# A change to a kernel

A Trainium2 kernel in Tile for eight cores. Each change is traced through the code before it is run; then its result is given, and at the end why.

## The inputs

From the reference program:

~~~python
D_MODEL = 1024
BATCH = 1
SEQ = 512
DEPTH = 2
GRID_W = 64
CTX_LEN = 256
CHUNK = 128
A_GROUPS = 4
A_W = D_MODEL // 2
A_GROUP_DIM = A_W // A_GROUPS
B_HEAD_DIM = 64
B_W = D_MODEL // 2
B_HEADS = B_W // B_HEAD_DIM
WIN_H = 8
WIN_W = 16
MIX_IN = 2 * A_W + 3 * B_W
MIX_OUT = A_W + B_W
CONV_K = 31
CONV_W = D_MODEL
FFN = 4 * D_MODEL
N_EVEN = (DEPTH + 1) // 2
N_ODD = DEPTH // 2
EPS = 1e-6
NEG = -1e30
kernel_name = "hybrid_gmlp_natten_conformer_dit"
_drawn_inputs = setup_float32
def setup_float32(seed: int = 0) -> dict:
    key = jax.random.key(0)
    ks = jax.random.split(key, 24)
    f32 = jnp.float32
    nrm = lambda k, shape, s: jax.random.normal(k, shape, f32) * s
    D = D_MODEL
    return {
        "x": nrm(ks[0], (BATCH, SEQ, D), 1.0),
        "c": nrm(ks[1], (BATCH, D), 1.0),
        "ctx": nrm(ks[2], (BATCH, CTX_LEN, D), 1.0),
        "c_ctx": nrm(ks[3], (D,), 1.0),
        "w_mod": nrm(ks[4], (DEPTH, D, 6 * D), 0.5 * D ** -0.5),
        "b_mod": nrm(ks[5], (DEPTH, 6 * D), 0.02),
        "norm_g": 1.0 + nrm(ks[6], (DEPTH, 2, D), 0.05),
        "w_in": nrm(ks[7], (N_EVEN, D, MIX_IN), D ** -0.5),
        "w_out": nrm(ks[8], (N_EVEN, MIX_OUT, D), MIX_OUT ** -0.5),
        "ln_v_g": 1.0 + nrm(ks[9], (N_EVEN, A_W), 0.05),
        "w_sp": nrm(ks[10], (N_EVEN, A_GROUPS, CHUNK, CHUNK), CHUNK ** -0.5),
        "b_sp": 1.0 + nrm(ks[11], (N_EVEN, A_GROUPS, CHUNK), 0.1),
        "rpb": nrm(ks[12], (N_EVEN, B_HEADS, 2 * WIN_H - 1, 2 * WIN_W - 1), 0.1),
        "w_pw1": nrm(ks[13], (N_ODD, D, 2 * CONV_W), D ** -0.5),
        "b_pw1": nrm(ks[14], (N_ODD, 2 * CONV_W), 0.02),
        "w_dw": nrm(ks[15], (N_ODD, CONV_K, CONV_W), CONV_K ** -0.5),
        "b_dw": nrm(ks[16], (N_ODD, CONV_W), 0.02),
        "ln_c_g": 1.0 + nrm(ks[17], (N_ODD, CONV_W), 0.05),
        "ln_c_b": nrm(ks[18], (N_ODD, CONV_W), 0.02),
        "w_pw2": nrm(ks[19], (N_ODD, CONV_W, D), CONV_W ** -0.5),
        "b_pw2": nrm(ks[20], (N_ODD, D), 0.02),
        "w_ff1": nrm(ks[21], (DEPTH, D, FFN), D ** -0.5),
        "w_ff2": nrm(ks[22], (DEPTH, FFN, D), FFN ** -0.5),
        "final_g": 1.0 + nrm(ks[23], (D,), 0.05),
    }
def setup_float32(seed=0):
    import zlib
    import numpy as np
    out = dict(_drawn_inputs(seed))
    spreads = {}
    factors = {'ctx': 129.424,
     'ln_v_g': 7.194,
     'b_sp': 3.472,
     'rpb': 52.464,
     'b_pw1': 8.0,
     'b_dw': 8.0,
     'ln_c_g': 6.062,
     'ln_c_b': 28.23,
     'b_pw2': 8.0,
     'c_ctx': 8.0}
    for name, (base, spread) in spreads.items():
        noise = np.random.default_rng([zlib.crc32(name.encode()), seed]).standard_normal(out[name].shape)
        drawn = base * np.exp(spread * noise) if base else spread * noise
        out[name] = __import__('jax').numpy.asarray(drawn.astype(out[name].dtype))
    for name, factor in factors.items():
        out[name] = (out[name] * factor).astype(out[name].dtype)
    return out
def setup_inputs():
    return {k: jnp.asarray(v).astype(jnp.bfloat16) for k, v in setup_float32(0).items()}
~~~

## The kernel

This version passes the check below. Parts that the changes do not touch are left out, as marked.

~~~python
import numpy as np
import ml_dtypes
import concourse.tile as tile
from concourse import bass, mybir
F32 = mybir.dt.float32
BF = mybir.dt.bfloat16
ACT = mybir.ActivationFunctionType
OP = mybir.AluOpType
AX = mybir.AxisListType
ALL = ("core_a", "core_b", "hbm")
PAIR = ("core_a", "core_b")
EPS = 1e-6
# ... lines 13 to 30 left out
    bf = ml_dtypes.bfloat16
    ident = np.eye(128)
    oh = np.zeros((128, 64))
# ... lines 34 to 37 left out
    sel = np.zeros((128, 256))
# ... lines 39 to 53 left out
def kernel(tc: tile.TileContext, ins: dict, outs: list) -> None:
    nc = tc.nc
    out = outs[0]
    consts_d = nc.inline_tensor(_constants(), name="own_consts")
    from contextlib import ExitStack
    with ExitStack() as es:
# ... lines 60 to 66 left out
        LNEXP, TANH, GELU = "natural_log_exp_and_others", "exp_and_others", "gelu_apprx_tanh_and_others"
        def table(name):
            act.preload_act_table_set(name)
        def T(shape, dt, name, tag=None):
            return wp.tile(shape, dt, name=name, tag=tag or name, bufs=1)
        def R(shape, dt, name, bufs):
            return wp.tile(shape, dt, name=name, tag=name, bufs=bufs)
        def acc(name):
            return ps.tile([128, 512], F32, name=name, tag="acc", bufs=4)
        def sml(name):
            return ps.tile([128, 512], F32, name=name, tag="sml", bufs=2)
        def tps(name, dt=F32):
            return ps.tile([128, 512 if dt == F32 else 1024], dt, name=name, tag="tps", bufs=2)
        def gate(load, after):
            tc.add_manual_dep(
                load.ins, after.ins.name,
                mybir.DependencyInfo(mybir.DependencyClass.Sync, mybir.DependencyReason.DATA),
                reason="load window",
            )
        r_e0 = T([128, 8, 32], F32, "r_e0")
        r_e1 = T([128, 8, 32], F32, "r_e1")
        r_e2 = T([128, 8, 48], F32, "r_e2")
        r_hx = [T([128, 4, 8, 64], BF, f"r_hx{i}") for i in range(2)]
        r_hc = T([128, 8, 8, 32], BF, "r_hc")
        r_mix = [T([128, 8, 32], BF, f"r_mix{i}") for i in range(2)]
# ... lines 92 to 94 left out
        r_cv = [T([128, 8, 32], BF, f"r_cv{i}") for i in range(2)]
        r_fin = [r_x[i][:].rearrange("p r k t -> p r (k t)") for i in range(2)]
        shared = [r_e0, r_e1, r_e2, r_hc, *r_hx, *r_mix, *r_x, *r_r, *r_rs, *r_cv]
        cst = T([128, 1216], BF, "cst")
        cT = T([128, 2], BF, "cT")
        xrow = T([96, 1024], BF, "xrow")
        stA = T([128, 128], BF, "stA")
        stB = T([66, 128], BF, "stB")
        wm = [T([128, 6144], BF, f"wm{l}") for l in range(2)]
        wi = T([128, 8, 6, 64], BF, "wi")
        rpb = T([15, 31], BF, "rpb")
        wsp = T([128, 128], BF, "wsp")
        bsp = T([64, 128], BF, "bsp")
        lnv = T([64, 1], BF, "lnv")
        wo = T([128, 8, 1024], BF, "wo", "wo")
# ... lines 110 to 120 stand in the diff
        sync.dma_start(out=wm[0][:, 1024:2048], in_=ins["w_mod"][0, :, 1024:2048])
# ... lines 122 to 132 stand in the diff
        pool.dma_start(out=lnv[:], in_=ins["ln_v_g"][0].unsqueeze(1))
        ident = cst[:, 0:128]
        oh = cst[:, 128:192]
        sel = cst[:, 192:448]
        mask = cst[:, 448:1216].rearrange("p (v b r c) -> p v b r c", v=3, b=2, r=8)
        onesm = T([128, 128], BF, "onesm")
# ... lines 139 to 144 stand in the diff
        vt = T([128, 9, 128], BF, "vt")
        ypad = T([128, 542], BF, "ypad")
        dve.memset(qT[0:64, :, :, :], 0.0)
        dve.memset(kT[0:64, :, :], 0.0)
        dve.memset(kcT[0:64, :], 0.0)
        dve.memset(vt[:, :, 0:64], 0.0)
        dve.memset(ypad[:, 0:15], 0.0)
        dve.memset(ypad[:, 527:542], 0.0)
# ... lines 153 to 158 left out
        def exchange(dst, src, pattern, kind):
            sem = next(sems)
            inc = cc.remote_dma_broadcast_einops(dst, src, remote_sem=sem, **{kind: pattern})
            cc.wait_inc(sem, inc, acquire=[dst])
        def gather(dst, src):
            n = len(src.shape) - 1
            f = " ".join("abc"[:n])
            exchange(dst, src, f"R p {f} -> S p R {f}", "repeat")
        def scatter(dst, src):
            n = len(src.shape) - 2
            f = " ".join("abc"[:n])
            exchange(dst, src, f"R p S {f} -> S p R {f}", "rearrange")
        def rsqrt(dst, src, tmp):
            act.activation(tmp, src, ACT.Ln, bias=epsb[0 : tmp.shape[0], :])
            act.activation(dst, tmp, ACT.Exp, scale=-0.5)
        def bc_t(v, n=32):
            return v.unsqueeze(1).to_broadcast([128, 8, n])
        def bc_f(v, n=32):
            return v.unsqueeze(2).to_broadcast([128, 8, n])
        ce = T([128, 2], F32, "ce")
        act.activation(ce[:], cT[:], ACT.Exp, scale=-1.0)
        dve.tensor_scalar(ce[:], ce[:], 1.0, None, OP.add)
        cr = T([128, 2], F32, "cr")
# ... lines 182 to 204 stand in the diff
            pe.transpose(xTv[:, k, :], xn[:, k * 128 : (k + 1) * 128], ident[0:96, 0:96])
        vA_t = tps("vA_t", BF)
# ... lines 207 to 212 stand in the diff
            return mv[:, l * 48 + s * 8 : l * 48 + s * 8 + 8]
        def gain(name, scale, l, s):
            a = T([128, 8], F32, name)
# ... lines 216 to 221 stand in the diff
        dve.tensor_tensor(mv[:, 0:16], m0v[:, :, 0], vA[:, 0:16], OP.add)
# ... lines 223 to 231 stand in the diff
        dve.tensor_tensor(mc[:], m0v[:, :, 1], vA[:, 0:16], OP.add)
# ... lines 233 to 263 stand in the diff
            p = sml("bias_ps")
# ... lines 265 to 272 stand in the diff
            dve.tensor_tensor(
# ... lines 274 to 296 stand in the diff
        f1s = [ins["w_ff1"][l].rearrange("(k p) n -> p k n", p=128) for l in range(2)]
        f2s = [ins["w_ff2"][l].rearrange("(k p) n -> p k n", p=128) for l in range(2)]
        for q in range(2):
            for h in range(2):
                src = ins["w_out"][0, h * 512 + q * 256 : h * 512 + (q + 1) * 256, :].rearrange("(r p) f -> p r f", p=64)
                sync.dma_start(out=wo[h * 64 : (h + 1) * 64, 4 * q : 4 * q + 4, :], in_=src)
        for q in range(2):
            sync.dma_start(out=wf1[0][:, 4 * q : 4 * q + 4, :], in_=f1s[0][:, 4 * q : 4 * q + 4, :])
        uT = T([64, 512], BF, "uT")
        gg = T([128, 4, 128], F32, "gg")
        act.activation(uT[:], uq_ps[0:64, :], ACT.Gelu_apprx_tanh)
# ... lines 308 to 319 stand in the diff
                    g_ps[:, n * 128 : n * 128 + 128], r_hx[k // 4][:, k % 4, 2 * n : 2 * n + 2, :].rearrange("p a b -> p (a b)"),
# ... lines 321 to 331 stand in the diff
            vk4[:, :, 8:56].rearrange("p r (b c) -> p b r c", c=16),
# ... lines 333 to 339 stand in the diff
            s_ps.append(s)
            qb = qT[:, b, :, :].rearrange("p r c -> p (r c)")
            pe.matmul(s[:, 0:256], ident, bias[:, (0, 1, 1, 2)[b], :], start=True, stop=False, skip_group_check=True)
            for blk in range(2):
                pe.matmul(
                    s[:, blk * 128 : blk * 128 + 128], qb,
                    kT[:, :, kcs + 16 * blk : kcs + 16 * blk + 16], start=False, stop=(blk == 1),
# ... lines 347 to 353 stand in the diff
            rs = R([128, 1], F32, "rsum", 4)
# ... lines 355 to 369 stand in the diff
        def values(b):
            kcs = (0, 8, 24, 32)[b]
            vs = [starts.index(kcs), starts.index(kcs + 16), 7, 8]
# ... lines 373 to 381 stand in the diff
        v_ps = tps("v_ps", BF)
        vv = v_ps[:, 0:576].rearrange("p (j c) -> p j c", j=9)
# ... lines 384 to 414 stand in the diff
            bsp[:].unsqueeze(1).to_broadcast([64, 4, 128]), OP.mult, OP.add,
        )
        sgr = sg[:].rearrange("p n (a c) -> p (n a) c", c=64)
# ... lines 418 to 437 stand in the diff
            p = sml("fold_ps")
            for m in range(nm):
                for k in range(8):
                    pe.matmul(
                        p[:, m : m + 1], w[:, k, m * 128 : m * 128 + 128], sh[:, k : k + 1],
                        start=(k == 0), stop=(k == 7),
                    )
# ... lines 445 to 451 stand in the diff
            return b
        bf = [None, None]
        def project(w, src, name):
            ps2 = [tps(f"{name}a"), tps(f"{name}b")]
            for f in range(8):
                for k in range(8):
                    pe.matmul(
# ... lines 459 to 469 stand in the diff
            rt = R([128, 32], F32, "rt", 2)
# ... lines 471 to 492 stand in the diff
                rv = r_r[i][:].rearrange("p r t -> p (r t)")
                for m in range(4):
                    p = acc("ff1_ps")
                    for k in range(8):
                        mm = pe.matmul(
                            p[:, 0:256], wf1[l][:, k, m * 128 : m * 128 + 128], r_x[i][:, :, k, :],
                            start=(k == 0), stop=(k == 7),
                        )
                        if first is None:
                            first = mm
                            loads(first)
                    t = R([128, 256], F32, "ft", 2)
                    dve.tensor_tensor(t[:], p[:, 0:256], rv, OP.mult)
# ... lines 506 to 512 stand in the diff
                p = acc("ff2_ps")
                for m in range(4):
                    pe.matmul(
                        p[:, 0:256], wf2[l][:, m, f * 128 : f * 128 + 128], hid[i][:, m, :],
                        start=(m == 0), stop=(m == 3),
                    )
                pv = p[:, 0:256].rearrange("p (r t) -> p r t", t=32)
                if f % 2:
                    dve.tensor_scalar(snd[i][:, :, f, :], pv, g[:, f : f + 1], None, OP.mult)
                else:
                    act.activation(snd[i][:, :, f, :], pv, ACT.Copy, scale=g[:, f : f + 1])
            def summed(i):
                p = tps("rs_ps")
                for r in range(8):
                    pe.matmul(
                        p[:, 0:256], ident, r_rs[i][:, r].rearrange("p f t -> p (f t)"), start=(r == 0), stop=(r == 7)
                    )
# ... lines 530 to 602 stand in the diff
            for s in (1, 0):
                p = acc("pw1_ps")
# ... lines 605 to 641 stand in the diff
            for k in range(8):
                pe.matmul(st[:, 32:64], onesm[:], csq[:, k, :], start=(k == 0), stop=(k == 7))
            cm = R([128, 64], F32, "cm", 2)
# ... lines 645 to 706 stand in the diff
                pe.transpose(fo_ps[32 * g : 32 * g + 32, (k % 2) * 128 : (k % 2) * 128 + 128], yf[:, k, :], ident)
# ... lines 708 to 714 stand in the diff
~~~

## The check

Each version is built for the chip and then run in the instruction-level simulator with its race detector on. The run must end, and the outputs must be finite and agree with the reference within bounds. A version can fail by a data race, a semaphore race, a deadlock, NaN or inf, wrong values, a read of memory that it has not written, or a refusal by the build. The simulator fills memory that was never written with NaN and refuses most reads of bytes that still belong to an earlier tile. Tile gives a tile its slot at its first write; tiles of one tag take their slots in the order in which the code first writes them, while other ready work may be reordered; a deadlock over slots is found when the kernel is built. The race detector takes semaphore waits and drains, with what follows from them, as order. Queue order serves between TensorE's matmuls and transposes, except in the row-tile case below; on another engine it does not order a compute instruction's write after an earlier compute instruction's read, whatever the distance. It also counts as data races, when nothing orders them, two engines on one PSUM bank and 32-partition quadrant, reads included; two matmuls from different row tiles of one tiling mode into one bank and quadrant; and two Pool instructions in which different Q7 cores both read or both write the same 16 partitions, the cores being counted from each operand's start partition. A wait on an engine's compute instruction covers its earlier compute instructions. Most reads of SBUF or PSUM bytes last written under another tensor's name are refused, padding included.

## Change 1, to the kernel above

~~~diff
--- before.py
+++ after.py
@@ -110,11 +110,10 @@
         wf1 = [T([128, 8, 512], BF, "wf1_0"), None]
         wf2 = [T([128, 4, 1024], BF, "wf2_0"), None]
         wp1 = T([128, 8, 2, 128], BF, "wp1")
-        table(LNEXP)
         pid = sync.partition_id()
         pidx = pid + 1 - 2 * (pid % 2)
         sync.dma_start(out=cT[:, 0:1], in_=ins["c"][0].unsqueeze(1))
-        act.dma_start(out=cT[:, 1:2], in_=ins["c_ctx"][:].unsqueeze(1))
+        sync.dma_start(out=cT[:, 1:2], in_=ins["c_ctx"][:].unsqueeze(1))
         act.dma_start(out=xrow[0:64, :], in_=ins["x"][0])
         act.dma_start(out=xrow[64:96, :], in_=ins["ctx"][0])
         sync.dma_start(out=wm[0][:, 0:1024], in_=ins["w_mod"][0, :, 0:1024])
@@ -122,11 +121,23 @@
         act.dma_start(out=cst[:, 0:128], in_=consts_d[:, 0:128])
         sync.dma_start(out=stA[0:96, :], in_=ins["b_mod"][:, :].rearrange("l (t f) -> (l t) f", f=128))
         sync.dma_start(out=stA[96:128, :], in_=ins["norm_g"][:, :, :].rearrange("l s (t f) -> (l s t) f", f=128))
-        act.dma_start(out=cst[:, 128:1216], in_=consts_d[:, 128:1216])
+        act.dma_start(out=cst[:, 128:448], in_=consts_d[:, 128:448])
+        act.dma_start(out=cst[:, 448:1216], in_=consts_d[:, 448:1216])
+        table(LNEXP)
         win = ins["w_in"][0].rearrange("(k p) n -> p k n", p=128)
         for s, base in enumerate((0, 1024, 2048, 1536, 512)):
             sync.dma_start(out=wi[:, :, s, :], in_=win[:, :, bass.ds(pid * 64 + base, 64)])
         sync.dma_start(out=wi[:, :, 5, :], in_=win[:, :, bass.ds(pidx * 64 + 512, 64)])
+        v8 = lambda ap: ap.rearrange("o (t f) -> (o t) f", f=128)
+        sync.dma_start(out=stB[0:8, :], in_=ins["final_g"][:].rearrange("(t f) -> t f", f=128))
+        sync.dma_start(out=stB[8:16, :], in_=v8(ins["ln_c_g"][:, :]))
+        sync.dma_start(out=stB[16:24, :], in_=v8(ins["ln_c_b"][:, :]))
+        sync.dma_start(out=stB[24:32, :], in_=v8(ins["b_pw2"][:, :]))
+        sync.dma_start(out=stB[32:63, :], in_=ins["w_dw"][0])
+        sync.dma_start(out=stB[63:64, :], in_=ins["b_dw"][:, :])
+        sync.dma_start(
+            out=stB[64:66, :], in_=ins["b_pw1"][0].rearrange("(s f) -> s f", s=2)[:, bass.ds(pid * 128, 128)]
+        )
         pool.dma_start(out=rpb[:], in_=ins["rpb"][0, 0])
         pool.dma_start(out=wsp[:], in_=ins["w_sp"][0, 0])
         pool.dma_start(out=bsp[:], in_=ins["b_sp"][0, 0:1, :].broadcast_to([64, 128]))
@@ -139,6 +150,8 @@
         dve.memset(onesm[:], 1.0 / 1024)
         epsb = T([128, 1], F32, "epsb")
         dve.memset(epsb[:], EPS)
+        tb = T([128, 15, 48], BF, "tb")
+        dve.memset(tb[:], 0.0)
         qT = T([128, 4, 8, 16], BF, "qT")
         kT = T([128, 8, 64], BF, "kT")
         kcT = T([128, 256], BF, "kcT")
@@ -182,23 +195,29 @@
         dve.reciprocal(cr[:], ce[:])
         sc = T([128, 2], BF, "sc")
         dve.tensor_tensor(sc[:], cr[:], cT[:], OP.mult)
-        def mod_partial(l, t0, n, dst, cols):
-            p = acc("mod_ps")
-            pv = p[:, 0 : 2 * n].rearrange("p (n c) -> p n c", c=2)
+        def mod_mm(l, t0, n, p):
+            cols = 1 if t0 or l else 2
             for j in range(n):
                 t = t0 + j
-                pe.matmul(pv[:, j, :], wm[l][:, t * 128 : (t + 1) * 128], sc[:], start=True, stop=True)
-            dve.tensor_copy(dst, pv[:, :, 0:cols])
+                pe.matmul(
+                    p[:, cols * j : cols * j + cols], wm[l][:, t * 128 : (t + 1) * 128], sc[:, 0:cols], start=True, stop=True
+                )
         e0 = T([128, 16, 2], F32, "e0")
-        mod_partial(0, 0, 16, e0[:], 2)
+        e0_ps = acc("mod_ps")
+        mod_mm(0, 0, 16, e0_ps)
+        dve.tensor_copy(e0[:], e0_ps[:, 0:32].rearrange("p (n c) -> p n c", c=2))
         gather(r_e0[:], e0[:].rearrange("p n c -> p (n c)"))
         xsq = T([96, 1024], BF, "xsq", "rl0")
         ssq = T([96, 1], F32, "ssq")
         act.activation(xsq[:], xrow[:], ACT.Square, scale=1.0 / 32, accum_out=ssq[:])
         srs = T([96, 1], F32, "srs")
         rsqrt(srs[:], ssq[:], ssq[:])
+        rp_ps = tps("rp_ps", BF)
+        pe.transpose(rp_ps[0:31, 0:15], rpb[:], ident[0:15, 0:15])
         xn = T([96, 1024], BF, "xn")
         dve.tensor_scalar(xn[:], xrow[:], srs[:], None, OP.mult)
+        rpbT = T([31, 15], BF, "rpbT")
+        dve.tensor_copy(rpbT[:], rp_ps[0:31, 0:15])
         xT_ps = tps("xT_ps", BF)
         xTv = xT_ps[:, 0:768].rearrange("p (k t) -> p k t", k=8)
         for k in range(8):
@@ -207,6 +226,16 @@
         pe.transpose(vA_t[:, 0:128], stA[:], ident)
         vA = T([128, 128], F32, "vA")
         dve.tensor_copy(vA[:], vA_t[:, 0:128])
+        for j in range(2):
+            p = sml("tb_ps")
+            for i in range(24):
+                o = 24 * j + i
+                pe.matmul(p[0:16, i * 15 : i * 15 + 15], oh[0:31, 47 - o : 63 - o], rpbT[:], start=True, stop=True)
+            act.copy(tb[0:16, :, j * 24 : j * 24 + 24], p[0:16, 0:360].rearrange("p (c d) -> p d c", d=15))
+        x0_ps = tps("x0_ps", BF)
+        x0v = x0_ps[:, 0:512].rearrange("p (k t) -> p k t", k=8)
+        for k in range(8):
+            pe.transpose(x0v[:, k, :], xrow[0:64, k * 128 : (k + 1) * 128], ident[0:64, 0:64])
         mv = T([128, 96], F32, "mv")
         mc = T([128, 16], F32, "mc")
         def vec(l, s):
@@ -216,6 +245,11 @@
             o = 96 + l * 16 + s * 8
             dve.scalar_tensor_tensor(a[:], scale, 1.0, vA[:, o : o + 8], OP.add, OP.mult)
             return a
+        def affine(k, dst, src, scale, shift):
+            if k % 3 == 2:
+                act.activation(dst, src, ACT.Identity, bias=shift[:, k : k + 1], scale=scale[:, k : k + 1])
+            else:
+                dve.tensor_scalar(dst, src, scale[:, k : k + 1], shift[:, k : k + 1], OP.mult, OP.add)
         m0 = T([128, 32], F32, "m0")
         dve.tensor_reduce(m0[:], r_e0[:].rearrange("p r f -> p f r"), AX.X, OP.add)
         m0v = m0[:].rearrange("p (n c) -> p n c", c=2)
@@ -223,9 +257,7 @@
         ax = gain("ax", vec(0, 1), 0, 0)
         hx = T([128, 8, 64], BF, "hx")
         for k in range(8):
-            dve.tensor_scalar(
-                hx[:, k, :], xTv[:, k, 0:64], ax[:, k : k + 1], mv[:, k : k + 1], OP.mult, OP.add
-            )
+            affine(k, hx[:, k, :], xTv[:, k, 0:64], ax, mv)
             if k == 3:
                 exchange(r_hx[0][:], hx[:, 0:4, :], "R p k t -> S p k R t", "repeat")
         exchange(r_hx[1][:], hx[:, 4:8, :], "R p k t -> S p k R t", "repeat")
@@ -233,31 +265,12 @@
         ac = gain("ac", mc[:, 8:16], 0, 0)
         hc = T([128, 8, 32], BF, "hc")
         for k in range(8):
-            dve.tensor_scalar(
-                hc[:, k, :], xTv[:, k, 64:96], ac[:, k : k + 1], mc[:, k : k + 1], OP.mult, OP.add
-            )
+            affine(k, hc[:, k, :], xTv[:, k, 64:96], ac, mc)
         gather(r_hc[:], hc[:])
         table(GELU)
-        x0_ps = tps("x0_ps", BF)
-        x0v = x0_ps[:, 0:512].rearrange("p (k t) -> p k t", k=8)
-        for k in range(8):
-            pe.transpose(x0v[:, k, :], xrow[0:64, k * 128 : (k + 1) * 128], ident[0:64, 0:64])
         x0 = [T([128, 8, 32], F32, f"x0{i}", f"xA{i}") for i in range(2)]
         for i in range(2):
-            dve.tensor_copy(x0[i][:], x0v[:, :, 32 * i : 32 * i + 32])
-        rp_ps = tps("rp_ps", BF)
-        pe.transpose(rp_ps[0:31, 0:15], rpb[:], ident[0:15, 0:15])
-        rpbT = T([31, 15], BF, "rpbT")
-        dve.tensor_copy(rpbT[:], rp_ps[0:31, 0:15])
-        tb = T([16, 15, 48], BF, "tb")
-        for j in range(2):
-            p = sml("tb_ps")
-            for i in range(24):
-                o = 24 * j + i
-                pe.matmul(p[0:16, i * 15 : i * 15 + 15], oh[0:31, 47 - o : 63 - o], rpbT[:], start=True, stop=True)
-            dve.tensor_copy(
-                tb[:, :, j * 24 : j * 24 + 24], p[0:16, 0:360].rearrange("p (c d) -> p d c", d=15)
-            )
+            act.copy(x0[i][:], x0v[:, :, 32 * i : 32 * i + 32])
         bias = T([128, 3, 256], BF, "bias")
         def bias_table(v):
             o = (16, 8, 0)[v]
@@ -265,8 +278,7 @@
             for blk in range(2):
                 for qr in range(8):
                     pe.matmul(
-                        p[:, blk * 128 : blk * 128 + 128],
-                        sel[0:16, 112 - 16 * qr : 240 - 16 * qr],
+                        p[:, blk * 128 : blk * 128 + 128], sel[:, 112 - 16 * qr : 240 - 16 * qr],
                         tb[:, 7 - qr : 15 - qr, o + 16 * blk : o + 16 * blk + 16],
                         start=(qr == 0), stop=(qr == 7),
                     )
@@ -274,23 +286,34 @@
                 bias[:, v, :], p[:, 0:256], mask[:, v].rearrange("p b r c -> p (b r c)"), OP.add
             )
         bias_table(0)
+        bias_table(1)
+        vB = T([128, 66], F32, "vB")
+        vB_ps = tps("vB_ps", BF)
+        pe.transpose(vB_ps[:, 0:66], stB[:], ident[0:66, 0:66])
+        dve.tensor_copy(vB[:], vB_ps[:, 0:66])
+        wdh = T([128, 31], F32, "wdh")
+        dve.tensor_scalar(wdh[:], vB[:, 32:63], 0.5, None, OP.mult)
+        diag = T([128, 31, 128], BF, "diag")
+        def taps(a, b):
+            for j in range(a, b):
+                pool.tensor_scalar(diag[:, j, :], ident, wdh[:, j : j + 1], None, OP.mult)
+        taps(0, 12)
         wspT_ps = tps("wspT_ps", BF)
         pe.transpose(wspT_ps[:, 0:128], wsp[:], ident)
         wspT = T([128, 128], BF, "wspT")
         dve.tensor_copy(wspT[:], wspT_ps[:, 0:128])
-        bias_table(1)
         uq_ps, vk_ps, g_ps, kc_ps = acc("uq_ps"), acc("vk_ps"), acc("g_ps"), acc("kc_ps")
-        for kh in range(2):
-            for dst, s in ((uq_ps, 0), (vk_ps, 2)):
-                for k in range(4 * kh, 4 * kh + 4):
-                    m = pe.matmul(
-                        dst[:], wi[:, k, s : s + 2, :].rearrange("p a b -> p (a b)"), r_hx[kh][:, k - 4 * kh, :, :],
-                        start=(k == 0), stop=(k == 7),
-                    )
-                    if k == 0 and s == 0:
-                        first_in = m
-            if kh == 0:
-                bias_table(2)
+        def proj_in(dst, s, kh):
+            for k in range(4 * kh, 4 * kh + 4):
+                m = pe.matmul(
+                    dst[:], wi[:, k, s : s + 2, :].rearrange("p a b -> p (a b)"), r_hx[kh][:, k - 4 * kh, :, :],
+                    start=(k == 0), stop=(k == 7),
+                )
+            return m
+        first_in = proj_in(uq_ps, 0, 0)
+        proj_in(vk_ps, 2, 0)
+        bias_table(2)
+        proj_in(uq_ps, 0, 1)
         ld = sync.dma_start(out=wm[0][:, 2048:4096], in_=ins["w_mod"][0, :, 2048:4096])
         gate(ld, first_in)
         sync.dma_start(out=wm[0][:, 4096:6144], in_=ins["w_mod"][0, :, 4096:6144])
@@ -308,12 +331,6 @@
         dve.tensor_scalar(
             qT[64:128, :, :, :], uq_ps[64:128, :].rearrange("p (r b c) -> p b r c", r=8, b=4), 0.125, None, OP.mult
         )
-        dve.tensor_copy(kT[64:128, :, :].rearrange("p a b -> p (a b)"), vk_ps[64:128, :])
-        for k in range(8):
-            pe.matmul(
-                kc_ps[:, 0:256], wi[:, k, 2:4, :].rearrange("p a b -> p (a b)"), r_hc[:, :, k, :],
-                start=(k == 0), stop=(k == 7),
-            )
         for n in range(4):
             for k in range(8):
                 pe.matmul(
@@ -321,11 +338,32 @@
                     wi[:, k, 4:6, :].rearrange("p a b -> p (a b)"), start=(k == 0), stop=(k == 7),
                 )
         act.activation(gg[:].rearrange("p a b -> p (a b)"), g_ps[:], ACT.Gelu_apprx_tanh)
+        proj_in(vk_ps, 2, 1)
+        gst = T([128, 4, 6], F32, "gst")
+        gmv = T([128, 4, 2], F32, "gmv")
+        gr = T([128, 4], F32, "gr")
+        gn = T([128, 4, 128], BF, "gn")
+        for n in range(4):
+            dve.bn_stats(gst[:, n, :], gg[:, n, :])
+        for n in range(4):
+            dve.bn_aggr(gmv[:, n, :], gst[:, n, :])
+        for k in range(8):
+            pe.matmul(
+                kc_ps[:, 0:256], wi[:, k, 2:4, :].rearrange("p a b -> p (a b)"), r_hc[:, :, k, :],
+                start=(k == 0), stop=(k == 7),
+            )
+        act.copy(kT[64:128, :, :].rearrange("p a b -> p (a b)"), vk_ps[64:128, :])
         table(LNEXP)
+        dve.tensor_copy(kcT[64:128, :], kc_ps[64:128, 0:256])
         starts = [0, 16, 32, 48, 8, 24, 40]
         vf = T([64, 9, 128], BF, "vf")
         vk4 = vk_ps[0:64, :].rearrange("p (r c) -> p r c", c=64)
-        dve.tensor_copy(kcT[64:128, :], kc_ps[64:128, 0:256])
+        grt = T([128, 4], F32, "grt")
+        rsqrt(gr[:], gmv[:, :, 1], grt[:])
+        for n in range(4):
+            pool.tensor_scalar(
+                gn[:, n, :], gg[:, n, :], gmv[:, n, 0:1], gr[:, n : n + 1], OP.subtract, OP.mult
+            )
         act.copy(vf[:, 0:4, :].rearrange("p b (r c) -> p b r c", c=16), vk4.rearrange("p r (b c) -> p b r c", c=16))
         dve.tensor_copy(
             vf[:, 4:7, :].rearrange("p b (r c) -> p b r c", c=16),
@@ -333,7 +371,7 @@
         )
         act.copy(vf[:, 7:9, :], kc_ps[0:64, 0:256].rearrange("p (j t) -> p j t", j=2))
         mixT = [T([128, 8, 32], BF, f"mixT{i}") for i in range(2)]
-        s_ps, pt, rsum, pn, pTs = [], [], [], [], []
+        s_ps, pt, rsum, pn, pTs, os_ = [], [], [], [], [], []
         def scores(b):
             kcs = (0, 8, 24, 32)[b]
             s = acc("s_ps")
@@ -347,7 +385,7 @@
                     skip_group_check=True,
                 )
             pe.matmul(s[:, 256:512], qb, kcT[:], start=True, stop=True, skip_group_check=True)
-        def softmax_a(b):
+        def top(b):
             nm = R([128, 1], F32, "nm", 4)
             dve.tensor_reduce(nm[:], s_ps[b][:], AX.X, OP.max, negate=True)
             p = R([128, 512], BF, "pt", 3)
@@ -355,15 +393,17 @@
             act.activation(p[:], s_ps[b][:], ACT.Exp, bias=nm[:], accum_out=rs[:])
             pt.append(p)
             rsum.append(rs)
-        def softmax_b(b):
+        def normed(b):
             ri = R([128, 1], F32, "rinv", 4)
             dve.reciprocal(ri[:], rsum[b][:])
             q = R([128, 512], BF, "pn", 2)
             dve.tensor_scalar(q[:], pt[b][:], ri[:], None, OP.mult)
+            pn.append(q)
+        def flip(b):
             t = tps("pT_ps", BF)
             tv = t[:, 0:512].rearrange("p (j t) -> p j t", j=4)
             for j in range(4):
-                pe.transpose(tv[:, j, :], q[:, j * 128 : j * 128 + 128], ident)
+                pe.transpose(tv[:, j, :], pn[b][:, j * 128 : j * 128 + 128], ident)
             pT = R([128, 4, 128], BF, "pT", 2)
             act.copy(pT[:], tv)
             pTs.append(pT)
@@ -373,9 +413,11 @@
             o = sml("o_ps")
             for j in range(4):
                 pe.matmul(o[:, 0:128], vt[:, vs[j], :], pTs[b][:, j, :], start=(j == 0), stop=(j == 3))
+            os_.append(o)
+        def mixed(b):
             dve.tensor_copy(
                 mixT[b // 2][64:128, :, 16 * (b % 2) : 16 * (b % 2) + 16],
-                o[64:128, 0:128].rearrange("p (r c) -> p r c", c=16),
+                os_[b][64:128, 0:128].rearrange("p (r c) -> p r c", c=16),
             )
         for b in range(3):
             scores(b)
@@ -384,31 +426,30 @@
         for j in range(9):
             pe.transpose(vv[:, j, :], vf[:, j, :], ident[0:64, 0:64])
         scores(3)
-        softmax_a(0)
-        softmax_a(1)
+        top(0)
+        top(1)
+        e1 = T([128, 32, 1], F32, "e1")
+        e1_ps = sml("e1_ps")
+        mod_mm(0, 16, 32, e1_ps)
+        normed(0)
+        flip(0)
+        top(2)
         dve.tensor_copy(vt[:, :, 64:128], vv)
-        softmax_b(0)
-        gst = T([128, 4, 6], F32, "gst")
-        gmv = T([128, 4, 2], F32, "gmv")
-        gr = T([128, 4], F32, "gr")
-        gn = T([128, 4, 128], BF, "gn")
-        for n in range(4):
-            dve.bn_stats(gst[:, n, :], gg[:, n, :])
-        for n in range(4):
-            dve.bn_aggr(gmv[:, n, :], gst[:, n, :])
-        grt = T([128, 4], F32, "grt")
-        rsqrt(gr[:], gmv[:, :, 1], grt[:])
+        normed(1)
+        flip(1)
+        dve.tensor_copy(e1[:], e1_ps[:, 0:32].unsqueeze(2))
+        gather(r_e1[:], e1[:].rearrange("p a b -> p (a b)"))
+        top(3)
         values(0)
-        softmax_a(2)
-        softmax_b(1)
-        values(1)
-        for n in range(4):
-            pool.tensor_scalar(
-                gn[:, n, :], gg[:, n, :], gmv[:, n, 0:1], gr[:, n : n + 1], OP.subtract, OP.mult
-            )
+        normed(2)
+        mixed(0)
         sp_ps = sml("sp_ps")
         for n in range(4):
             pe.matmul(sp_ps[:, n * 128 : n * 128 + 128], gn[:, n, :], wspT[:], start=True, stop=True)
+        flip(2)
+        values(1)
+        normed(3)
+        mixed(1)
         sg = T([64, 4, 128], BF, "sg")
         dve.scalar_tensor_tensor(
             sg[:], sp_ps[0:64, :].rearrange("p (n q) -> p n q", q=128), lnv[:],
@@ -418,20 +459,17 @@
         ur = uT[:].rearrange("p (r c) -> p r c", c=64)
         dve.tensor_tensor(mixT[0][0:64, :, :], sgr[:, :, 0:32], ur[:, :, 0:32], OP.mult)
         scatter(r_mix[0][:], mixT[0][:])
-        softmax_a(3)
-        softmax_b(2)
-        e1 = T([128, 32, 1], F32, "e1")
-        mod_partial(0, 16, 32, e1[:], 1)
-        gather(r_e1[:], e1[:].rearrange("p a b -> p (a b)"))
         dve.tensor_tensor(mixT[1][0:64, :, :], sgr[:, :, 32:64], ur[:, :, 32:64], OP.mult)
+        flip(3)
         values(2)
-        softmax_b(3)
+        mixed(2)
         values(3)
+        mixed(3)
         scatter(r_mix[1][:], mixT[1][:])
         m1 = T([128, 32], F32, "m1")
         dve.tensor_reduce(m1[:], r_e1[:].rearrange("p r f -> p f r"), AX.X, OP.add)
         dve.tensor_tensor(mv[:, 16:48], m1[:], vA[:, 16:48], OP.add)
-        def fold_in(l, s, g, w, nm, name, half=None):
+        def fold_in(l, s, g, w, nm, name, on_act):
             a = gain(f"a{name}", vec(l, s + 1), l, g)
             sh = T([128, 8], BF, f"sh{name}")
             dve.tensor_copy(sh[:], vec(l, s))
@@ -445,7 +483,7 @@
             b = T([128, nm], F32, f"b{name}")
             dve.tensor_copy(b[:], p[:, 0:nm])
             for k in range(8):
-                if k % 4 == 3:
+                if k < on_act:
                     act.activation(w[:, k, :], w[:, k, :], ACT.Copy, scale=a[:, k : k + 1])
                 else:
                     dve.tensor_scalar(w[:, k, :], w[:, k, :], a[:, k : k + 1], None, OP.mult)
@@ -459,11 +497,13 @@
                         ps2[f // 4][:, (f % 4) * 32 : (f % 4) * 32 + 32], w[:, k, f * 128 : f * 128 + 128],
                         src[:, k, :], start=(k == 0), stop=(k == 7),
                     )
-            return [ps2[f // 4][:, (f % 4) * 32 : (f % 4) * 32 + 32] for f in range(8)]
-        def send_tokens(i, x, pay):
+            return ps2
+        def send_tokens(i, pay):
             gather(r_x[i][:], pay[:])
             sq = R([128, 8, 32], BF, "sq", 2)
             act.activation(sq[:], pay[:], ACT.Square)
+            return sq
+        def send_scales(i, sq):
             p = sml("st_ps")
             for k in range(8):
                 pe.matmul(p[:, 0:32], onesm[:], sq[:, k, :], start=(k == 0), stop=(k == 7))
@@ -471,22 +511,30 @@
             rr = R([128, 32], F32, "rr", 2)
             rsqrt(rr[:], p[:, 0:32], rt[:])
             gather(r_r[i][:], rr[:])
+        def gated_residual(i, banks, g, x, xo):
+            pay = R([128, 8, 32], BF, "pay", 2)
+            tmp = R([128, 8, 32], F32, "tmp", 2)
+            for h in range(2):
+                s = slice(4 * h, 4 * h + 4)
+                dve.tensor_tensor(
+                    tmp[:, s, :], banks[h][:, 0:128].rearrange("p (f t) -> p f t", t=32),
+                    g[:, s].unsqueeze(2).to_broadcast([128, 4, 32]), OP.mult,
+                )
+                dve.tensor_tensor(pay[:, s, :], tmp[:, s, :], x[:, s, :], OP.add)
+            sq = send_tokens(i, pay)
+            pool.tensor_tensor(xo[:], tmp[:], x[:], OP.add)
+            return sq
         x1 = [T([128, 8, 32], F32, f"x1{i}", f"xB{i}") for i in range(2)]
         x2 = [T([128, 8, 32], F32, f"x2{i}", f"xA{i}") for i in range(2)]
         xb = [T([128, 8, 32], F32, f"xb{i}", f"xB{i}") for i in range(2)]
         x3 = [T([128, 8, 32], F32, f"x3{i}", f"xA{i}") for i in range(2)]
-        def out_proj(i):
-            y = project(wo, r_mix[i], "y_ps")
-            pay = R([128, 8, 32], BF, "pay", 2)
-            for f in range(8):
-                dve.scalar_tensor_tensor(pay[:, f, :], y[f], vec(0, 2)[:, f : f + 1], x0[i][:, f, :], OP.mult, OP.add)
-            send_tokens(i, None, pay)
-            for f in range(8):
-                dve.scalar_tensor_tensor(x1[i][:, f, :], y[f], vec(0, 2)[:, f : f + 1], x0[i][:, f, :], OP.mult, OP.add)
-        out_proj(0)
-        bf[0] = fold_in(0, 3, 1, wf1[0], 4, "f0")
-        out_proj(1)
-        def ffn(l, x, filler, loads):
+        bf[0] = fold_in(0, 3, 1, wf1[0], 4, "f0", 5)
+        sq0 = gated_residual(0, project(wo, r_mix[0], "y_ps"), vec(0, 2), x0[0], x1[0])
+        y1 = project(wo, r_mix[1], "y_ps")
+        send_scales(0, sq0)
+        sq1 = gated_residual(1, y1, vec(0, 2), x0[1], x1[1])
+        taps(12, 20)
+        def ffn(l, loads, pre, mid, after0, after1):
             hid = [T([128, 4, 256], BF, f"hid{l}{i}", f"hid{i}") for i in range(2)]
             first = None
             for i in range(2):
@@ -506,7 +554,7 @@
                     rl = R([128, 256], BF, "rl", 2)
                     act.activation(rl[:], t[:], ACT.Relu, bias=bf[l][:, m : m + 1])
                     dve.tensor_tensor(hid[i][:, m, :], rl[:], rl[:], OP.mult)
-                    filler(4 * i + m)
+                    pre(4 * i + m)
             g = vec(l, 5)
             snd = [T([128, 8, 8, 32], BF, f"snd{l}{i}", f"snd{i}") for i in range(2)]
             def ff2(i, f):
@@ -530,73 +578,73 @@
                 return p[:, 0:256].rearrange("p (f t) -> p f t", t=32)
             for f in range(8):
                 ff2(0, f)
+                if f == 3:
+                    mid()
             scatter(r_rs[0][:], snd[0][:])
-            for f in range(8):
+            for f in range(6):
                 ff2(1, f)
+            p = summed(0)
+            ff2(1, 6)
+            st = after0(p)
+            ff2(1, 7)
             scatter(r_rs[1][:], snd[1][:])
-            return summed
-        v8 = lambda ap: ap.rearrange("o (t f) -> (o t) f", f=128)
-        vB = T([128, 66], F32, "vB")
+            return after1(st, summed)
         gB = T([128, 8], F32, "gB")
         gH = T([128, 8], F32, "gH")
-        wdh = T([128, 31], F32, "wdh")
         bgt = T([128, 1], F32, "bgt")
         bat = T([128, 1], F32, "bat")
-        diag = T([128, 31, 128], BF, "diag")
         e2 = T([128, 48, 1], F32, "e2")
-        bp = []
+        wp2 = T([128, 8, 1024], BF, "wp2", "wo")
+        p2 = ins["w_pw2"][0].rearrange("(k p) n -> p k n", p=128)
+        def load_p2(q):
+            return sync.dma_start(out=wp2[:, 2 * q : 2 * q + 2, :], in_=p2[:, 2 * q : 2 * q + 2, :])
         def loads0(first):
             ld = sync.dma_start(out=wf2[0][:], in_=f2s[0])
             gate(ld, first)
-            sync.dma_start(out=stB[0:8, :], in_=ins["final_g"][:].rearrange("(t f) -> t f", f=128))
-            sync.dma_start(out=stB[8:16, :], in_=v8(ins["ln_c_g"][:, :]))
-            sync.dma_start(out=stB[16:24, :], in_=v8(ins["ln_c_b"][:, :]))
-            sync.dma_start(out=stB[24:32, :], in_=v8(ins["b_pw2"][:, :]))
-            sync.dma_start(out=stB[32:63, :], in_=ins["w_dw"][0])
-            sync.dma_start(out=stB[63:64, :], in_=ins["b_dw"][:, :])
-            sync.dma_start(
-                out=stB[64:66, :], in_=ins["b_pw1"][0].rearrange("(s f) -> s f", s=2)[:, bass.ds(pid * 128, 128)]
-            )
             sync.dma_start(out=wm[1][:, 0:3072], in_=ins["w_mod"][1, :, 0:3072])
             sync.dma_start(out=wm[1][:, 3072:6144], in_=ins["w_mod"][1, :, 3072:6144])
             p1 = ins["w_pw1"][0].rearrange("(k p) (s n) -> p k s n", p=128, s=2)
-            for s in range(2):
-                sync.dma_start(out=wp1[:, :, s, :], in_=p1[:, :, s, bass.ds(pid * 128, 128)])
-        def filler0(j):
-            if j == 3:
-                vB_ps = tps("vB_ps", BF)
-                pe.transpose(vB_ps[:, 0:66], stB[:], ident[0:66, 0:66])
-                dve.tensor_copy(vB[:], vB_ps[:, 0:66])
-                dve.tensor_scalar(wdh[:], vB[:, 32:63], 0.5, None, OP.mult)
-            if j >= 4:
-                for t in range(8 * (j - 4), min(8 * (j - 4) + 8, 31)):
-                    dve.tensor_scalar(diag[:, t, :], ident, wdh[:, t : t + 1], None, OP.mult)
-        summed = ffn(0, x1, filler0, loads0)
-        mod_partial(1, 0, 48, e2[:], 1)
-        gather(r_e2[:], e2[:].rearrange("p a b -> p (a b)"))
-        m2 = T([128, 48], F32, "m2")
-        dve.tensor_reduce(m2[:], r_e2[:].rearrange("p r f -> p f r"), AX.X, OP.add)
-        dve.tensor_tensor(mv[:, 48:96], m2[:], vA[:, 48:96], OP.add)
-        def residual(i, x, xo, name):
-            p = summed(i)
+            for t in range(2):
+                sync.dma_start(out=wp1[:, :, t, :], in_=p1[:, :, t, bass.ds(pid * 128, 128)])
+            load_p2(0)
+        def pre0(j):
+            if j == 0:
+                send_scales(1, sq1)
+            if j == 1:
+                taps(20, 31)
+            if j == 7:
+                p = sml("e2_ps")
+                mod_mm(1, 0, 48, p)
+                dve.tensor_copy(e2[:], p[:, 0:48].unsqueeze(2))
+                gather(r_e2[:], e2[:].rearrange("p a b -> p (a b)"))
+        def mid0():
+            m2 = T([128, 48], F32, "m2")
+            dve.tensor_reduce(m2[:], r_e2[:].rearrange("p r f -> p f r"), AX.X, OP.add)
+            dve.tensor_tensor(mv[:, 48:96], m2[:], vA[:, 48:96], OP.add)
+            bp = fold_in(1, 0, 0, wp1[:].rearrange("p k s n -> p k (s n)"), 2, "p1", 0)
+            dve.tensor_tensor(gB[:], vec(1, 2), vB[:, 24:32], OP.mult)
+            dve.tensor_scalar(gH[:], vec(1, 2), 0.5, None, OP.mult)
+            dve.tensor_tensor(bat[:], bp[:, 0:1], vB[:, 64:65], OP.add)
+            dve.tensor_tensor(bgt[:], bp[:, 1:2], vB[:, 65:66], OP.add)
+            dve.tensor_scalar(bgt[:], bgt[:], 0.5, None, OP.mult)
+        def residual(i, p, x, xo):
             pay = R([128, 8, 32], BF, "pay", 2)
             dve.tensor_tensor(pay[:], p, x[:], OP.add)
-            send_tokens(i, None, pay)
+            sq = send_tokens(i, pay)
             dve.tensor_tensor(xo[:], p, x[:], OP.add)
-        residual(0, x1[0], x2[0], "x2")
-        bp = fold_in(1, 0, 0, wp1[:].rearrange("p k s n -> p k (s n)"), 2, "p1")
-        dve.tensor_tensor(gB[:], vec(1, 2), vB[:, 24:32], OP.mult)
-        dve.tensor_scalar(gH[:], vec(1, 2), 0.5, None, OP.mult)
-        dve.tensor_tensor(bat[:], bp[:, 0:1], vB[:, 64:65], OP.add)
-        dve.tensor_tensor(bgt[:], bp[:, 1:2], vB[:, 65:66], OP.add)
-        dve.tensor_scalar(bgt[:], bgt[:], 0.5, None, OP.mult)
-        residual(1, x1[1], x2[1], "x2")
-        table(TANH)
-        for i in range(2):
-            dve.tensor_tensor(xb[i][:], x2[i][:], bc_f(gB[:]), OP.add)
-        wp2 = T([128, 8, 1024], BF, "wp2", "wo")
-        p2 = ins["w_pw2"][0].rearrange("(k p) n -> p k n", p=128)
+            return sq
+        def after0_0(p):
+            return residual(0, p, x1[0], x2[0])
+        def after1_0(sq, summed):
+            send_scales(0, sq)
+            sq1 = residual(1, summed(1), x1[1], x2[1])
+            for i in range(2):
+                pool.tensor_tensor(xb[i][:], x2[i][:], bc_f(gB[:]), OP.add)
+            return sq1
+        sq1c = ffn(0, loads0, pre0, mid0, after0_0, after1_0)
         yv = ypad[:, 15:527].rearrange("p (r c) -> p r c", c=64)
+        wf1[1] = T([128, 8, 512], BF, "wf1_1", "wm0")
+        wf2[1] = T([128, 4, 1024], BF, "wf2_1", "wm1")
         for i in range(2):
             rv = r_r[i][:].rearrange("p r t -> p (r t)")
             pw = []
@@ -605,37 +653,47 @@
                 for k in range(8):
                     mm = pe.matmul(p[:, 0:256], wp1[:, k, s, :], r_x[i][:, :, k, :], start=(k == 0), stop=(k == 7))
                     if i == 0 and s == 1 and k == 0:
-                        for q in range(4):
-                            ld = sync.dma_start(out=wp2[:, 2 * q : 2 * q + 2, :], in_=p2[:, 2 * q : 2 * q + 2, :])
+                        for q in range(2):
+                            ld = sync.dma_start(out=wf1[1][:, 4 * q : 4 * q + 4, :], in_=f1s[1][:, 4 * q : 4 * q + 4, :])
                             if q == 0:
                                 gate(ld, mm)
+                        for q in range(1, 4):
+                            load_p2(q)
+                pw.append(p)
+            if i == 0:
+                send_scales(1, sq1c)
+                table(TANH)
+            glu = []
+            for j, p in enumerate(pw):
                 t = R([128, 256], F32, "ft", 2)
                 dve.tensor_tensor(t[:], p[:, 0:256], rv, OP.mult)
                 o = R([128, 256], BF, "glu", 2)
-                if s == 1:
+                if j == 0:
                     act.activation(o[:], t[:], ACT.Tanh, bias=bgt[:], scale=0.5)
                 else:
                     act.activation(o[:], t[:], ACT.Identity, bias=bat[:])
-                pw.append(o)
+                glu.append(o)
             dve.scalar_tensor_tensor(
-                yv[:, :, 32 * i : 32 * i + 32], pw[0][:].rearrange("p (r t) -> p r t", t=32), 1.0,
-                pw[1][:].rearrange("p (r t) -> p r t", t=32), OP.add, OP.mult,
+                yv[:, :, 32 * i : 32 * i + 32], glu[0][:].rearrange("p (r t) -> p r t", t=32), 1.0,
+                glu[1][:].rearrange("p (r t) -> p r t", t=32), OP.add, OP.mult,
             )
         table(LNEXP)
-        def conv(i):
-            p = acc("cv_ps")
-            for j in range(31):
+        cvp = [acc("cv_ps") for i in range(2)]
+        def conv(i, a, b):
+            for j in range(a, b):
                 pe.matmul(
-                    p[:, 0:256], diag[:, j, :], ypad[:, j : j + 512].rearrange("p (r c) -> p r c", c=64)[:, :, 32 * i : 32 * i + 32],
+                    cvp[i][:, 0:256], diag[:, j, :],
+                    ypad[:, j : j + 512].rearrange("p (r c) -> p r c", c=64)[:, :, 32 * i : 32 * i + 32],
                     start=(j == 0), stop=(j == 30),
                 )
-            cv = R([128, 8, 32], BF, "cv", 2)
-            act.activation(cv[:].rearrange("p r t -> p (r t)"), p[:, 0:256], ACT.Identity, bias=vB[:, 63:64])
-            scatter(r_cv[i][:], cv[:])
-        def conv_tail(i):
+            if b == 31:
+                cv = R([128, 8, 32], BF, "cv", 2)
+                act.activation(cv[:].rearrange("p r t -> p (r t)"), cvp[i][:, 0:256], ACT.Identity, bias=vB[:, 63:64])
+                scatter(r_cv[i][:], cv[:])
+        def conv_stats(i):
             v = r_cv[i]
             csq = R([128, 8, 32], BF, "sq", 2)
-            first = act.activation(csq[:], v[:], ACT.Square)
+            act.activation(csq[:], v[:], ACT.Square)
             st = sml("cst_ps")
             for k in range(8):
                 pe.matmul(st[:, 0:32], onesm[:], v[:, k, :], start=(k == 0), stop=(k == 7))
@@ -645,62 +703,57 @@
             dve.tensor_copy(cm[:], st[:, 0:64])
             cvr = R([128, 32], F32, "cvr", 2)
             dve.tensor_tensor(cvr[:], cm[:, 0:32], cm[:, 0:32], OP.mult)
+            z = R([128, 8, 32], F32, "z", 2)
+            dve.tensor_tensor(z[:], v[:], bc_t(cm[:, 0:32]), OP.subtract)
             dve.tensor_tensor(cvr[:], cm[:, 32:64], cvr[:], OP.subtract)
             dve.tensor_scalar(cvr[:], cvr[:], 0.0, None, OP.max)
             crs = R([128, 32], F32, "rr", 2)
             rt = R([128, 32], F32, "rt", 2)
             rsqrt(crs[:], cvr[:], rt[:])
             table(TANH)
-            z = R([128, 8, 32], F32, "z", 2)
-            dve.tensor_tensor(z[:], v[:], bc_t(cm[:, 0:32]), OP.subtract)
+            dve.tensor_tensor(z[:], z[:], bc_f(vB[:, 8:16]), OP.mult)
             dve.tensor_tensor(z[:], z[:], bc_t(crs[:]), OP.mult)
-            dve.tensor_tensor(z[:], z[:], bc_f(vB[:, 8:16]), OP.mult)
             dve.tensor_tensor(z[:], z[:], bc_f(vB[:, 16:24]), OP.add)
             zt = R([128, 8, 32], F32, "zt", 1)
             act.activation(zt[:], z[:], ACT.Tanh, scale=0.5)
             table(LNEXP)
             sl = R([128, 8, 32], BF, "sl", 2)
             dve.scalar_tensor_tensor(sl[:], zt[:], 1.0, z[:], OP.add, OP.mult)
-            y = project(wp2, sl, "y2_ps")
-            pay = R([128, 8, 32], BF, "pay", 2)
-            for f in range(8):
-                dve.scalar_tensor_tensor(pay[:, f, :], y[f], gH[:, f : f + 1], xb[i][:, f, :], OP.mult, OP.add)
-            send_tokens(i, None, pay)
-            for f in range(8):
-                dve.scalar_tensor_tensor(x3[i][:, f, :], y[f], gH[:, f : f + 1], xb[i][:, f, :], OP.mult, OP.add)
-            return first
-        conv(0)
-        conv(1)
-        first = conv_tail(0)
-        wf1[1] = T([128, 8, 512], BF, "wf1_1", "wm0")
-        wf2[1] = T([128, 4, 1024], BF, "wf2_1", "wm1")
-        for q in range(2):
-            ld = sync.dma_start(out=wf1[1][:, 4 * q : 4 * q + 4, :], in_=f1s[1][:, 4 * q : 4 * q + 4, :])
-            if q == 0:
-                gate(ld, first)
-        bf[1] = fold_in(1, 3, 1, wf1[1], 4, "f1")
-        conv_tail(1)
+            return sl
+        conv(0, 0, 31)
+        bf[1] = fold_in(1, 3, 1, wf1[1], 4, "f1", 0)
+        conv(1, 0, 18)
+        sl0 = conv_stats(0)
+        conv(1, 18, 31)
+        y0 = project(wp2, sl0, "y2_ps")
+        sl1 = conv_stats(1)
+        sq0 = gated_residual(0, y0, gH, xb[0], x3[0])
+        y1 = project(wp2, sl1, "y2_ps")
+        send_scales(0, sq0)
+        sq1 = gated_residual(1, y1, gH, xb[1], x3[1])
         def loads1(first):
             ld = sync.dma_start(out=wf2[1][:], in_=f2s[1])
             gate(ld, first)
-        summed = ffn(1, x3, lambda j: None, loads1)
         ov = out[0].rearrange("(r h t) (g f) -> h g t r f", h=2, t=32, g=4)
-        for i in range(2):
-            p = summed(i)
+        def last_a(i, p):
             x4 = R([128, 8, 32], F32, "z", 2)
             dve.tensor_tensor(x4[:], p, x3[i][:], OP.add)
             sq = R([128, 8, 32], BF, "sq", 2)
             act.activation(sq[:], x4[:], ACT.Square)
+            xg = R([128, 8, 32], F32, "tmp", 2)
+            dve.tensor_tensor(xg[:], x4[:], bc_f(vB[:, 0:8]), OP.mult)
+            return sq, xg
+        def last_b(i, sq, xg):
             st = sml("st_ps")
             for k in range(8):
                 pe.matmul(st[:, 0:32], onesm[:], sq[:, k, :], start=(k == 0), stop=(k == 7))
             rt = R([128, 32], F32, "rt", 2)
             rr = R([128, 32], F32, "rr", 2)
             rsqrt(rr[:], st[:, 0:32], rt[:])
-            xg = R([128, 8, 32], F32, "xg", 2)
-            dve.tensor_tensor(xg[:], x4[:], bc_f(vB[:, 0:8]), OP.mult)
-            yf = R([128, 8, 32], BF, "yf", 2)
+            yf = R([128, 8, 32], BF, "pay", 2)
             dve.tensor_tensor(yf[:], xg[:], bc_t(rr[:]), OP.mult)
+            return yf
+        def last_c(i, yf):
             fo_ps = tps("fo_ps", BF)
             for k in range(8):
                 g = k // 2
@@ -708,7 +761,15 @@
             fo = R([128, 256], BF, "fo", 2)
             act.copy(fo[:], fo_ps[:, 0:256])
             gather(r_fin[i], fo[:])
-        for i in range(2):
             for g in range(4):
-                eng = (sync, act)[g % 2]
+                eng = (sync, act)[g % 2] if i else sync
                 eng.dma_start(out=ov[i, g], in_=r_fin[i][32 * g : 32 * g + 32, :, :])
+        def after0_1(p):
+            return last_a(0, p)
+        def after1_1(st, summed):
+            yf0 = last_b(0, *st)
+            p1 = summed(1)
+            last_c(0, yf0)
+            last_c(1, last_b(1, *last_a(1, p1)))
+        none = lambda *a: None
+        ffn(1, loads1, lambda j: send_scales(1, sq1) if j == 0 else None, none, after0_1, after1_1)
~~~

### Trace

1. Hunks in the diff's order.
 - Loads: `c_ctx` to sync, `cst` load split at 448, `table(LNEXP)` moved down, `stB` loads moved up from `loads0`.
 - `tb` grows to 128 partitions and gets a memset.
 - `mod_mm` replaces `mod_partial`, with 1 or 2 columns per tile of weights.
 - `rp_ps`, `tb_ps`, `x0_ps` move up. `affine` sends k=2,5 to ACT. `x0` copies go to ACT.
 - `bias_table` reads all 128 rows of `sel` and `tb`. `vB`, `wdh`, `diag` move up, and the taps go to Pool.
 - `proj_in` splits the uq and vk groups; the gate statistics and `gn` move up.
 - Attention becomes `top`, `normed`, `flip`, `values`, `mixed`; tags `pt`, `pn`, `pT`, `tps`, `sml`.
 - `gated_residual`, `send_scales`, and ffn hooks; tags `pay`, `tmp`, `sq`, `xA`, `xB`.
 - `wf1[1]`, `wp2` loads move up; `conv` is split; the final stage runs inside ffn; `xg`, `yf` move to tags `tmp`, `pay`.

2. Does the 128-row bias matmul read unwritten rows? `dve.memset(tb[:], 0.0)` writes all of `tb`, then `act.copy(tb[0:16, ...])` writes 24 columns for j=0 and 24 for j=1, giving 48. Rows 16 to 127 stay zero. `sel` is `cst[:, 192:448]`, fully loaded by the 128:448 DMA. Constant rows times zero add nothing, so the product equals the earlier 16-row one. Slice for qr=7: 0:128; for qr=0: 112:240, inside 256.

3. `mod_mm` columns. l=0,t0=0: cols=2, column 2j, j=15 ends at 32, and the copy reads `(n c)` over 0:32. l=0,t0=16: cols=1, 32 columns. l=1,t0=0: `t0 or l` is 1, cols=1, 48 columns. Each column is a start-and-stop matmul, so cleared bits do no harm to data (the Trainium skill's PSUM page: bits are cleared, not bytes). The e1 weights 2048:6144 are loaded by the two DMAs behind `gate(ld, first_in)`. That gate now names the k=3 matmul, which needs none of those bytes.

4. Early `tps` slots, two banks: `rp_ps`, `xT_ps`, `vA_t`, `x0_ps`, `vB_ps`, `wspT_ps`, `v_ps`. `vA_t` needs `rp_ps` released by the `rpbT` copy, which stands earlier. If `x0_ps` must wait for `xT_ps`, the readers are the hx and hc affines, which need `r_e0`, `vA` and ACT/DVE work. Does any of that need a PE instruction after the x0 transposes? `e0` comes from the first PE work and `vA_t` precedes. No cycle. `wspT_ps` needs at worst `x0_ps`, released by `act.copy(x0[i]...)`, which is earlier in the code.

5. `affine` on ACT reads bf16 PSUM at even columns with fp32 pointer scale and bias; legal. Alternating DVE and ACT on the `xT_ps` bank is a cross-engine pair that the framework orders. `mv[:, 0:16]` and `mc` are written before.

6. `stB`: rows 0:8, 8:16, 16:24, 24:32, 32:63, 63:64, 64:66 make 66, all written before the transpose. `vB` precedes `wdh`, which precedes `taps`. Pool reads `ident`, an SBUF bf16 tile, and an SBUF pointer; all start at partition 0, so each Q7 core keeps its own 16 partitions. taps 0:12, 12:20, 20:31 cover 31.

7. Open groups: uq, vk, g, kc hold the four `acc` banks, one each. `proj_in(vk_ps, 2, 0)` leaves a group open while g accumulates elsewhere; kh=1 resumes at k=4 without start. `bias_table(2)` uses `sml`. kT, kcT and vf copies follow all k=7 matmuls of vk and kc.

8. Attention slots. `pt` has 3: `top(3)` needs pt0, read by `normed(0)` earlier. `pn` has 2: `normed(2)` needs pn0, read by `flip(0)`. `pT` has 2: `flip(2)` needs pT0, read by `values(0)`, and `flip(3)` needs pT1, read by `values(1)`. All these stand earlier. `tps`: `flip(0)` takes the wspT bank, `flip(1)` the `v_ps` bank, released by the `vt` copy just before `normed(1)`. `sml`: bias 2, e1, o0, sp, o1, o2, o3. o1 needs o0, read by `mixed(0)` earlier; o2 needs o1, read by `mixed(1)` earlier; o3 needs `sp_ps`, read by `sg`. No wait runs backward. `mixT[0]` has both `mixed(0)` and `mixed(1)` before its scatter.

9. `gated_residual`: `banks[h][:, 0:128]` gives four f of 32 columns; h=0 and 1 cover eight. `tmp` and `x` are SBUF, so Pool never touches PSUM. `y1` reuses the `tps` banks after `gated_residual(0)` read them. `sq` has two slots: sq0, sq1; the next `sq` in `residual(0)` needs sq0, read by `send_scales(0)`; sq1 is read in `pre0(0)`. `sq1` binds late: `pre0` runs before the conv stage rebinds it.

10. x tags: `x2[i]` needs `x0[i]` read by the Pool add; `xb[i]` needs `x1[i]` read by `residual(i)`, both finished in code before `after1_0`'s loop; `x3[i]` needs `x2[i]`, read by the xb add. These are local dependencies.

11. Can a peer overwrite a receive buffer still being read? Second `r_x[0]` payload: sent after `summed(0)`, which needs `r_rs[0]` from all cores; each sends that after `ff2(0, 7)`, which needs hid[0], hence its reads of `r_x[0]` and `r_r[0]`. `r_x[1]`: `summed(1)` gives the same for hid[1]. Third payload: needs `r_cv[0]` from every core, sent after conv(0), whose shifted windows cross both halves of `ypad`, hence both pw1 passes. Second `r_rs[0]`: needs peers' third `r_x[0]`, sent after their `summed(0)`. `r_fin[0]` shares `r_x[0]`: sent after `summed(0)` and `summed(1)` of layer 1. All are chained by semaphore waits.

12. Does `summed(0)` on PE before `ff2(1, 6)` stall cores mutually? Every core scatters `r_rs[0]` before that point, so each can proceed. The same holds for `conv_stats(0)` between the conv(1) parts: `r_cv[0]` left earlier, and `cvp[1]` keeps its own bank from tap 0 to 30.

13. Late weights: `wf1[1]` takes `wm0`, last read by the e1 matmuls; `wf2[1]` takes `wm1`, last read by the e2 matmuls; `wp2` takes `wo` after `y1`. `load_p2` covers q=0 then 1 to 3. `fold_in(1, 3, 1, ...)` follows those loads, and mv 48:96 is written in `mid0`. The z reorder multiplies the gain before `crs`; same product, then the shift.

14. Space: dropped `xg` and `yf`, added `tmp`, with `tb` reserving its bytes per partition as before; growth is nil. The semaphore list stands in unprinted lines; the exchange count is unchanged.

15. The riskiest access is the earlier second gather into `r_x[0]`, closed by the all-core `r_rs[0]` wait in step 11. No fault was found; the forecast is a pass, with residual doubt over unprinted lines.

Verdict before the run: it passes the check (chance of passing: 80 in 100).

### Result

The version passed the check.

## Why change 1 passed

A near version read memory that it had not written, or went out of bounds:

~~~text
concourse.bass_interp.WorkerFailure: Worker process crashed during simulation: 1 (exit code 1), 2 (exit code 1), 3 (exit code 1), 6 (exit code 1), 8 (exit code 1)
Worker 1 raised RuntimeError: Attempt to read data for sbuf tensor r_r1_113 (id: 17) accessed memory that's uninitialized
(The other workers' errors are in this exception's `raised`, and on stderr.)
~~~

From that version to this one:

~~~diff
--- before.py
+++ after.py
@@ -609,4 +609,6 @@
             load_p2(0)
         def pre0(j):
+            if j == 0:
+                send_scales(1, sq1)
             if j == 1:
                 taps(20, 31)
@@ -640,5 +642,5 @@
                 pool.tensor_tensor(xb[i][:], x2[i][:], bc_f(gB[:]), OP.add)
             return sq1
-        sq1 = ffn(0, loads0, pre0, mid0, after0_0, after1_0)
+        sq1c = ffn(0, loads0, pre0, mid0, after0_0, after1_0)
         yv = ypad[:, 15:527].rearrange("p (r c) -> p r c", c=64)
         wf1[1] = T([128, 8, 512], BF, "wf1_1", "wm0")
@@ -660,5 +662,5 @@
                 pw.append(p)
             if i == 0:
-                send_scales(1, sq1)
+                send_scales(1, sq1c)
                 table(TANH)
             glu = []
~~~

The change splits `send_tokens`: `gather(r_x[i][:], pay[:])` stays there, while `gather(r_r[i][:], rr[:])` moves into `send_scales`, so each caller must now send the scales itself. The weakest point is layer 0's FFN. `send_scales(0, sq0)` precedes it, but for i = 1 the call sits inside a hook.

`pre(4 * i + m)`, here `pre0`, runs at the end of each m trip. At i = 0, m = 0 it calls `send_scales(1, sq1)`. The first read of `r_r[1]` is `dve.tensor_tensor(t[:], p[:, 0:256], rv, OP.mult)` at i = 1, m = 0, four trips later. `exchange` declares the count with `acquire=[dst]`, so that read waits for the scales.

The near version lacks those two lines of `pre0`; its first write of `r_r[1]` comes only in the pw1 stage. Its message, a read of uninitialized `r_r1_113`, fits. The message does not name the reading instruction, but in the code only this multiply, at i = 1, reads `r_r[1]` before that write. The rule, no read before a write, comes from the check and the message. The kernel before the change was protected because `send_tokens` in `out_proj(1)` also gathered `r_r[1]` before `ffn`. The rename to `sq1c` passes on the same tile.

On a chip. No chip run of this version is shown, and a pass in the simulator leaves that open.

The trace in hindsight. The forecast was right. Step 9 came nearest to the deciding line: "sq1 is read in `pre0(0)`", but it followed the slots of `sq` and never asked who writes `r_r[1]` before the i = 1 multiply. Step 11 closed the reuse of `r_x` and `r_r` by later payloads, not the first write of `r_r[1]`, and step 15 named `r_x[0]` as the riskiest access.

Step 2 rested partly on left-out lines for the constant rows, and step 14 on an unprinted semaphore list; its exchange count does recount as unchanged. The run settles both doubts for the simulator.

To carry over. When a helper that sent two buffers is split and one send moves into a hook, list for each index the call that now writes that buffer, and check that it comes before the first read in the loop that runs the hook.
